# Splitting the constant load, reordering the startup TensorE work, and gathering expert tokens from a three-way bf16 split of the normalised activations

A Trainium2 kernel in raw Bass, reviewed for correctness before it was run.

## The reference

~~~python
import math
import jax, jax.numpy as jnp
from jax import lax
import numpy as np
D_MODEL = 1024
BATCH = 1
SEQ = 256
DEPTH = 1
N_BRANCH = 4
BRANCH_W = D_MODEL // 4
POOL_WINDOWS = (2, 4, 8, 16)
POOL_GROUPS = len(POOL_WINDOWS)
POOL_GW = BRANCH_W // POOL_GROUPS
SG_HEADS = 4
SG_CHUNK = 128
SG_HD = BRANCH_W // SG_HEADS
CONV_WIDTH = 31
ATT_HEADS = 4
ATT_HD = BRANCH_W // ATT_HEADS
ATT_BLOCK = 128
COL_SIZES = (
    BRANCH_W,
    2 * BRANCH_W,
    2 * BRANCH_W,
    BRANCH_W,
    BRANCH_W,
    BRANCH_W,
    ATT_HEADS,
    N_BRANCH * D_MODEL,
)
COL_TOTAL = int(sum(COL_SIZES))
COL_SPLITS = tuple(int(i) for i in np.cumsum(COL_SIZES)[:-1])
N_EXPERTS = 64
TOP_K = 6
N_GROUPS = 8
TOPK_GROUPS = 4
EXPERT_FF = 256
SHARED_FF = 256
ROUTE_SCALE = 2.5
MOE_CHUNK = 128
EPS = 1e-6
N_MOD = 6
kernel_name = "hybrid_pool_sgmlp_conformer_fox_moe_adaln"
def rms_norm(x, g):
    x32 = x.astype(jnp.float32)
    y = x32 * lax.rsqrt(jnp.mean(x32 * x32, axis=-1, keepdims=True) + EPS)
    return (y * g.astype(jnp.float32)).astype(x.dtype)
def layer_norm(x, g, b):
    x32 = x.astype(jnp.float32)
    mu = jnp.mean(x32, axis=-1, keepdims=True)
    var = jnp.mean(jnp.square(x32 - mu), axis=-1, keepdims=True)
    y = (x32 - mu) * lax.rsqrt(var + EPS)
    return (y * g.astype(jnp.float32) + b.astype(jnp.float32)).astype(x.dtype)
def multiscale_pool(u, w_pool, scale):
    B, S, _ = u.shape
    ug = u.reshape(B, S, POOL_GROUPS, POOL_GW).astype(jnp.float32)
    cs = jnp.cumsum(ug, axis=1)
    count = jnp.arange(1, S + 1, dtype=jnp.float32)
    outs = []
    for gi, w in enumerate(POOL_WINDOWS):
        csg = cs[:, :, gi]
        lag = jnp.pad(csg, ((0, 0), (w, 0), (0, 0)))[:, :S]
        mean = (csg - lag) / jnp.minimum(count, float(w))[None, :, None]
        outs.append(mean - ug[:, :, gi])
    pooled = jnp.stack(outs, axis=2)
    y = jnp.einsum('bsgc,gcd->bsgd', pooled, w_pool.astype(jnp.float32)).reshape(B, S, BRANCH_W)
    return (y * scale.astype(jnp.float32)).astype(u.dtype)
def spatial_gating(z, ln_g, ln_b, w_s, b_s):
    B, S, _ = z.shape
    z = jax.nn.gelu(z)
    u, v = jnp.split(z, 2, axis=-1)
    v = layer_norm(v, ln_g, ln_b)
    vb = v.reshape(B, S // SG_CHUNK, SG_CHUNK, SG_HEADS, SG_HD)
    causal = jnp.tril(jnp.ones((SG_CHUNK, SG_CHUNK), dtype=w_s.dtype))
    s = jnp.einsum('hts,bnshc->bnthc', w_s * causal, vb)
    s = s + jnp.transpose(b_s)[None, None, :, :, None]
    return u * s.reshape(B, S, BRANCH_W)
def conformer_conv(z, conv_w, conv_b, ln_g, ln_b):
    a, g = jnp.split(z, 2, axis=-1)
    y = a * jax.nn.sigmoid(g)
    y = lax.conv_general_dilated(
        y, conv_w[:, None, :].astype(y.dtype), window_strides=(1,),
        padding=[(CONV_WIDTH - 1, 0)], dimension_numbers=('NWC', 'WIO', 'NWC'),
        feature_group_count=BRANCH_W) + conv_b
    y = layer_norm(y, ln_g, ln_b)
    return jax.nn.silu(y)
def forgetting_attention(q, k, v, f_logit):
    B, S, H, dh = q.shape
    nb = S // ATT_BLOCK
    log_f = jax.nn.log_sigmoid(f_logit.astype(jnp.float32))
    cum = jnp.cumsum(log_f, axis=1)
    cum_k = jnp.transpose(cum, (0, 2, 1))
    k32 = k.astype(jnp.float32)
    v32 = v.astype(jnp.float32)
    qb = jnp.transpose(q.reshape(B, nb, ATT_BLOCK, H, dh), (1, 0, 2, 3, 4))
    cb = jnp.transpose(cum.reshape(B, nb, ATT_BLOCK, H), (1, 0, 3, 2))
    starts = jnp.arange(nb, dtype=jnp.int32) * ATT_BLOCK
    kpos = jnp.arange(S, dtype=jnp.int32)
    scale = 1.0 / math.sqrt(dh)
    def one_block(args):
        q_blk, c_blk, start = args
        logits = jnp.einsum('bqhd,bkhd->bhqk', q_blk.astype(jnp.float32), k32) * scale
        logits = logits + c_blk[..., None] - cum_k[:, :, None, :]
        qpos = start + jnp.arange(ATT_BLOCK, dtype=jnp.int32)
        mask = kpos[None, :] <= qpos[:, None]
        logits = jnp.where(mask[None, None], logits, -jnp.inf)
        p = jax.nn.softmax(logits, axis=-1)
        return jnp.einsum('bhqk,bkhd->bqhd', p, v32)
    out = lax.map(one_block, (qb, cb, starts))
    out = jnp.transpose(out, (1, 0, 2, 3, 4)).reshape(B, S, H * dh)
    return out.astype(q.dtype)
def mixer_sublayer(h, w_in, b_f, pool_w, pool_scale, sg_ln_g, sg_ln_b, sg_w, sg_b,
                   conv_w, conv_b, conv_ln_g, conv_ln_b, w_branch, w_out):
    B, S, D = h.shape
    proj = jnp.einsum('bsd,dc->bsc', h, w_in)
    z_pool, z_sg, z_conv, q, k, v, f_logit, gate_cols = jnp.split(proj, COL_SPLITS, axis=-1)
    y_a = multiscale_pool(z_pool, pool_w, pool_scale)
    y_b = spatial_gating(z_sg, sg_ln_g, sg_ln_b, sg_w, sg_b)
    y_c = conformer_conv(z_conv, conv_w, conv_b, conv_ln_g, conv_ln_b)
    y_d = forgetting_attention(q.reshape(B, S, ATT_HEADS, ATT_HD),
                               k.reshape(B, S, ATT_HEADS, ATT_HD),
                               v.reshape(B, S, ATT_HEADS, ATT_HD),
                               f_logit + b_f)
    ys = jnp.stack([y_a, y_b, y_c, y_d.astype(y_a.dtype)], axis=2)
    branch = jnp.einsum('bsnc,ncd->bsnd', ys, w_branch)
    gates = jax.nn.sigmoid(gate_cols).reshape(B, S, N_BRANCH, D)
    merged = jnp.sum(gates * branch, axis=2)
    return jnp.einsum('bsd,de->bse', merged, w_out)
def moe_ffn(h, router_w, router_bias, w1, w3, w2, sw1, sw3, sw2):
    B, S, D = h.shape
    T = B * S
    t = h.reshape(T, D)
    scores = jax.nn.sigmoid(jnp.einsum('td,de->te', t, router_w).astype(jnp.float32))
    sel = scores + router_bias.astype(jnp.float32)
    grouped = sel.reshape(T, N_GROUPS, N_EXPERTS // N_GROUPS)
    group_score = jnp.sum(lax.top_k(grouped, 2)[0], axis=-1)
    _, gidx = lax.top_k(group_score, TOPK_GROUPS)
    gmask = jnp.sum(jax.nn.one_hot(gidx, N_GROUPS, dtype=jnp.float32), axis=1) > 0
    emask = jnp.repeat(gmask, N_EXPERTS // N_GROUPS, axis=1)
    _, eidx = lax.top_k(jnp.where(emask, sel, -jnp.inf), TOP_K)
    w = jnp.take_along_axis(scores, eidx, axis=1)
    w = w / jnp.sum(w, axis=-1, keepdims=True) * ROUTE_SCALE
    dense_gates = jnp.sum(jax.nn.one_hot(eidx, N_EXPERTS, dtype=jnp.float32) * w[..., None], axis=1)
    nchunk = T // MOE_CHUNK
    def chunk_fn(args):
        tc, gc = args
        a = jnp.einsum('td,edf->tef', tc, w1)
        b = jnp.einsum('td,edf->tef', tc, w3)
        hid = jax.nn.silu(a) * b * gc[:, :, None].astype(tc.dtype)
        return jnp.einsum('tef,efd->td', hid, w2)
    routed = lax.map(chunk_fn, (t.reshape(nchunk, MOE_CHUNK, D),
                                dense_gates.reshape(nchunk, MOE_CHUNK, N_EXPERTS))).reshape(T, D)
    shared = jnp.einsum('tf,fd->td', jax.nn.silu(t @ sw1) * (t @ sw3), sw2)
    return (routed + shared).reshape(B, S, D)
def setup_inputs(seed: int = 0) -> dict:
    key = jax.random.key(seed)
    ks = jax.random.split(key, 32)
    f32 = jnp.float32
    n = lambda i, shape: jax.random.normal(ks[i], shape, dtype=f32)
    L, D, E = DEPTH, D_MODEL, N_EXPERTS
    return {
        "x": n(0, (BATCH, SEQ, D)),
        "c": n(1, (BATCH, D)),
        "w_in": n(2, (L, D, COL_TOTAL)) * D ** -0.5,
        "b_f": 3.0 + 0.5 * n(3, (L, ATT_HEADS)),
        "pool_w": n(4, (L, POOL_GROUPS, POOL_GW, POOL_GW)) * POOL_GW ** -0.5,
        "pool_scale": 1.0 + 0.1 * n(5, (L, BRANCH_W)),
        "sg_ln_g": 1.0 + 0.1 * n(6, (L, BRANCH_W)),
        "sg_ln_b": 0.02 * n(7, (L, BRANCH_W)),
        "sg_w": n(8, (L, SG_HEADS, SG_CHUNK, SG_CHUNK)) * (0.5 * SG_CHUNK ** -0.5),
        "sg_b": 1.0 + 0.1 * n(9, (L, SG_HEADS, SG_CHUNK)),
        "conv_w": n(10, (L, CONV_WIDTH, BRANCH_W)) * CONV_WIDTH ** -0.5,
        "conv_b": 0.02 * n(11, (L, BRANCH_W)),
        "conv_ln_g": 1.0 + 0.1 * n(12, (L, BRANCH_W)),
        "conv_ln_b": 0.02 * n(13, (L, BRANCH_W)),
        "w_branch": n(14, (L, N_BRANCH, BRANCH_W, D)) * BRANCH_W ** -0.5,
        "w_out": n(15, (L, D, D)) * D ** -0.5,
        "mix_norm_g": 1.0 + 0.1 * n(16, (L, D)),
        "ffn_norm_g": 1.0 + 0.1 * n(17, (L, D)),
        "ada_w": n(18, (L, D, N_MOD * D)) * (0.5 * D ** -0.5),
        "ada_b": 0.02 * n(19, (L, N_MOD * D)),
        "router_w": n(20, (L, D, E)) * D ** -0.5,
        "router_bias": 0.01 * n(21, (L, E)),
        "exp_w1": n(22, (L, E, D, EXPERT_FF)) * D ** -0.5,
        "exp_w3": n(23, (L, E, D, EXPERT_FF)) * D ** -0.5,
        "exp_w2": n(24, (L, E, EXPERT_FF, D)) * EXPERT_FF ** -0.5,
        "shared_w1": n(25, (L, D, SHARED_FF)) * D ** -0.5,
        "shared_w3": n(26, (L, D, SHARED_FF)) * D ** -0.5,
        "shared_w2": n(27, (L, SHARED_FF, D)) * SHARED_FF ** -0.5,
        "final_norm_g": 1.0 + 0.1 * n(28, (D,)),
    }
def reference(x, c, w_in, b_f, pool_w, pool_scale, sg_ln_g, sg_ln_b, sg_w, sg_b,
              conv_w, conv_b, conv_ln_g, conv_ln_b, w_branch, w_out, mix_norm_g, ffn_norm_g,
              ada_w, ada_b, router_w, router_bias, exp_w1, exp_w3, exp_w2,
              shared_w1, shared_w3, shared_w2, final_norm_g):
    B = x.shape[0]
    c_act = jax.nn.silu(c)
    for l in range(DEPTH):
        mod = (c_act @ ada_w[l] + ada_b[l]).reshape(B, N_MOD, D_MODEL)
        shift_m, scale_m, gate_m = mod[:, 0, None], mod[:, 1, None], mod[:, 2, None]
        shift_f, scale_f, gate_f = mod[:, 3, None], mod[:, 4, None], mod[:, 5, None]
        h = rms_norm(x, mix_norm_g[l]) * (1.0 + scale_m) + shift_m
        mix = mixer_sublayer(h, w_in[l], b_f[l], pool_w[l], pool_scale[l], sg_ln_g[l], sg_ln_b[l],
                             sg_w[l], sg_b[l], conv_w[l], conv_b[l], conv_ln_g[l], conv_ln_b[l],
                             w_branch[l], w_out[l])
        x = x + gate_m * mix
        h = rms_norm(x, ffn_norm_g[l]) * (1.0 + scale_f) + shift_f
        ffn = moe_ffn(h, router_w[l], router_bias[l], exp_w1[l], exp_w3[l], exp_w2[l],
                      shared_w1[l], shared_w3[l], shared_w2[l])
        x = x + gate_f * ffn
    return rms_norm(x, final_norm_g)
_drawn_inputs = setup_inputs
def setup_inputs(seed=0):
    import zlib
    import numpy as np
    out = dict(_drawn_inputs(seed))
    spreads = {}
    factors = {'sg_ln_g': 3.095, 'sg_ln_b': 26.535, 'conv_b': 3.527, 'conv_ln_b': 3.761}
    for name, (base, spread) in spreads.items():
        noise = np.random.default_rng([zlib.crc32(name.encode()), seed]).standard_normal(out[name].shape)
        drawn = base * np.exp(spread * noise) if base else spread * noise
        out[name] = __import__('jax').numpy.asarray(drawn.astype(out[name].dtype))
    for name, factor in factors.items():
        out[name] = (out[name] * factor).astype(out[name].dtype)
    return out
~~~

## The kernel before

This version passed the check below.

Parts that the change does not touch are left out, as marked.

~~~python
from contextlib import ExitStack
import concourse.bass as bass
from concourse import mybir
F32 = mybir.dt.float32
I32 = mybir.dt.int32
ALU = mybir.AluOpType
ACT = mybir.ActivationFunctionType
AX = mybir.AxisListType.X
P = 128
D = 1024
T = 256
TB = T // P
KD = D // P
BW = 256
NB = 4
HEADS = 4
HD = BW // HEADS
TAPS = 31
E = 64
TOPK = 6
GROUPS = 8
TOPG = 4
ROUTE_SCALE = 2.5
FF = 256
CAP = 64
PAIRS = E // 2
MAX_PASS = T // CAP
EPS = 1e-6
NEG = -1e30
COL = {"pool": 0, "sg_u": 256, "sg_v": 512, "conv_a": 768, "conv_g": 1024, "q": 1280, "k": 1536,
       "v": 1792, "f": 2048, "gate": 2052}
RING_PAIRS = 2
SLOTS = 6 * RING_PAIRS
UNIT = 2048
MIX = ["conv_g", "conv_a", "q", "k", "v", "sg_v", "sg_u", "pool"]
CONV_AT = 4
LAG = 3
N_GATE = 16
def unit_plan():
    units = [("ada", i) for i in range(8)] + [("mix", i) for i in range(8)]
    for g in range(N_GATE):
        if g % 4 == 3:
            units.append(("branch", g // 4))
        units += [("gate", g), ("ada", 8 + g)]
    units += [("out", i) for i in range(4)] + [("sw1", 0), ("sw3", 0), ("sw2", 0)]
    return units
UNITS = unit_plan()
SLOT = {u: i % SLOTS for i, u in enumerate(UNITS)}
BEFORE = {u: UNITS[i - SLOTS] for i, u in enumerate(UNITS) if i >= SLOTS}
FILLS = {u: i // SLOTS for i, u in enumerate(UNITS)}
CONST = {"ident": 128, "upper": 128, "strict": 128, "ones": 256, "rows4": 128, "mask": 384,
         "inv": 512, "iota": 64, "thr": 3, "bias_sel": 24 * 32}
C_AT, C_W = {}, 0
for _n, _w in CONST.items():
    C_AT[_n] = C_W
    C_W += _w
PARAM = {"c": 8, "mix_g": 8, "pool_scale": 2, "conv_b": 2, "conv_g": 2, "conv_beta": 2,
         "conv_w": 2 * TAPS, "b_f": 1}
P_AT, P_W = {}, 0
for _n, _w in PARAM.items():
    P_AT[_n] = P_W
    P_W += _w
MISC = {"wf": KD * HEADS, "sg_w": HEADS * P, "pool_w": 2 * P, "sg_g": BW, "sg_beta": BW, "sg_bias": 2 * T}
M_AT, M_W = {}, 0
for _n, _w in MISC.items():
    M_AT[_n] = M_W
    M_W += _w
OUT_BANK = [6, 7, 4, 5]
def decoder_layer(nc, a, out):
    with ExitStack() as ctx:
        def sb(name, shape, dt=F32):
            return ctx.enter_context(nc.sbuf_tensor(name, shape, dt))
        def sem(name):
            return ctx.enter_context(nc.semaphore(name))
        def carver(region, size):
            at = [0]
            def carve(*shape, parts=P):
                n = 1
                for d in shape:
                    n *= d
                flat = region[0:parts, at[0]:at[0] + n]
                at[0] += n
                assert at[0] <= size, (at[0], size)
# ... lines 84 to 89 left out
        ring = sb("ring", [P, SLOTS, UNIT])
        const = sb("const", [P, C_W])
        par = sb("par", [P, P_W])
        misc = sb("misc", [P, M_W])
# ... lines 94 to 125 left out
        PAD = TAPS - 1
        PP = 16
        KA = HD + 2
# ... lines 129 to 135 left out
        probT = reg2[:, 0:HEADS * 384].rearrange("p (h t) -> p h t", h=HEADS)
        h2 = reg2[:, :].rearrange("p (b d) -> p b d", b=TB)
        reg3 = sb("reg3", [P, 2 * D])
        c3 = carver(reg3, 2 * D)
        zv, tv, zu, tu = c3(TB, BW), c3(TB, BW), c3(2, T), c3(2, T)
        gate_m, scale_f = reg3[:, 0:D], reg3[:, D:2 * D]
        final_g = scale_f
        reg4 = sb("reg4", [P, 2 * D])
        prob = reg4[:, 0:HEADS * 384].rearrange("p (h t) -> p h t", h=HEADS)
        gate_f, shift_f = reg4[:, 0:D], reg4[:, D:2 * D]
        W5 = 5 * (PP + T)
        reg5 = sb("reg5", [P, W5])
        junk = reg5[:, 0:D]
        c5 = carver(reg5, W5)
        w2s, w4s, w8s = c5(2, PP + T), c5(2, PP + T), c5(PP + T)
        W6 = 8284
        reg6 = sb("reg6", [P, W6])
        c6 = carver(reg6, W6)
        y = c6(NB, 2, T)
        gb = c6(2 * T)
        glu = c6(2, PAD + T)
        conv = c6(2, T)
        sq_c = c6(2, T)
        sig_c = c6(2, T)
        mean_c, rs_c = sig_c[:, 0, :], sig_c[:, 1, :]
        zp = c6(2, PP + T)
        pooled = c6(2, T)
        sig = c6(LAG + 2, 2 * T)
        logit = sig[:, 0:2, 0:384]
        v_sb = sig[:, 2, :].rearrange("p (b c) -> p b c", b=TB)
        fz = sig[0:HEADS, 3:5, :].rearrange("p a t -> p (a t)")[:, 0:3 * T].rearrange("p (r t) -> p r t", r=3)
        c6 = carver(reg6, W6)
        c6(NB * 2 * T + 2 * T)
        take = c6(2, TB, P)
        gtake = c6(2, TB, P)
        xg = c6(2, KD, P)
        turned = c6(2, 4, P)
        y_sb = c6(D)
        c5 = carver(reg5, W5)
        sg1, th, hid = c5(FF), c5(FF), c5(FF)
        c6 = carver(reg6, NB * 2 * T)
        score, sel, gt = c6(TB, E), c6(TB, E), c6(TB, E)
        eq, pre, picked = c6(TB, E), c6(TB, E), c6(TB, E)
        top = c6(TB, GROUPS, 8)
        gs, gt_g, eq_g, pre_g = (c6(TB, GROUPS) for _ in range(4))
        EP = E + 4
        pos = c6(TB, EP)
        gates = c6(TB, EP)
        hid_s = c6(TB, FF)
        c4 = carver(reg4, 2 * D)
        c4(D)
        hidT_s = c4(TB, 2, P)
        bank = [ctx.enter_context(nc.psum_tensor(f"bank{i}", [P, 512], F32)) for i in range(8)]
        B_UNIT = [0, 1]
        B_ADA, B_CAST = 2, 3
        B_OUT = [0, 1, 2, 3]
        B_GATH, B_HID, B_Y = 4, 5, [6, 7]
        landed = [sem(f"landed{s}") for s in range(SLOTS)]
        w13_landed = [sem(f"w13_landed{r}") for r in range(RING_PAIRS)]
        w2_landed = [sem(f"w2_landed{r}") for r in range(RING_PAIRS)]
        w13_used = [sem(f"w13_used{r}") for r in range(RING_PAIRS)]
        w2_used = [sem(f"w2_used{r}") for r in range(RING_PAIRS)]
        names = """x_in const_in par_in ada_b_in misc_in late_in v_step a_step p_step
            final_in c_sig c_rep x_sq x_var x_rstd xn_done xT_done ada_done ada_read vec_done ac_done h_done
            unit_done f_done f_read exp_f cum_done cum_rows  conv_done
            q_done k_done tv_done sigv_done v_var v_rstd vn_done tu_done sigu_done
            sgw_done sg_done sg_y pooled_done pool_mm pool_y zero_done
            csum_done conv_c cvar_done conv_var conv_rstd conv_n conv_sig conv_y
            logits_done logit_done exp_done prob_done pT_done pT_read av_done av_y
            gb_done merged_done branch_done part2_done cast_done cast_read out_mm
            x2_done x2_sq x2_var x2_rstd h2_done h2T_done h2T_read
            sc_mm score_done picked_done rank_done npass_done sh_done sh_sig sh_hid sh_T sh_TT
            take_raw take_built gathered gath_read sig1_done th_done hid_done turn_done turn_read
            y0_done y_read pos_next sum_done x3_done x3_sq x3_var x3_rstd fin_done stored""".split()
        S = {n: sem(n) for n in names}
        unit_read = [sem(f"unit_read{b}") for b in range(2)]
        def cn(name, lo=0, hi=None):
            at = C_AT[name]
            return const[:, at + lo:at + (CONST[name] if hi is None else hi)]
        def pr(name, lo=0, hi=None):
            at = P_AT[name]
            return par[:, at + lo:at + (PARAM[name] if hi is None else hi)]
        ident = cn("ident")
        def unit(u):
            return ring[:, SLOT[u], :]
# ... lines 221 to 227 left out
        def source(u):
            kind, i = u
            if kind == "ada":
                return a["ada_w"][0, :, i * 256:(i + 1) * 256].rearrange("(p k) n -> p k n", k=KD)
            if kind in ("mix", "gate"):
# ... lines 233 to 241 left out
        def used_up(u):
            kind, i = u
            return {"ada": (S["ada_done"], i + 1), "mix": (S["unit_done"], i + 1), "gate": (S["unit_done"], 9 + i),
                    "branch": (S["branch_done"], 4 * i + 4), "out": (S["out_mm"], 4)}[kind]
        w13_src = [a[n][0].rearrange("e (p k) f -> e p (k f)", k=KD) for n in ("exp_w1", "exp_w3")]
# ... lines 247 to 249 left out
        def _(sp):
            sp.dma_start(x_sb[:, :, :], a["x"][0].rearrange("(b p) d -> p b d", p=P)).then_inc(S["x_in"], 16)
            for u in UNITS:
# ... lines 253 to 258 left out
                sp.dma_start(dst, src).then_inc(landed[SLOT[u]], 16)
            sp.wait_ge(S["npass_done"], 1)
            passes = sp.value_load(n_pass[0:1, 0:1], min_val=1, max_val=MAX_PASS)
            with sp.Fori(0, passes) as ps:
# ... lines 263 to 273 left out
                            sp.dma_start(ring[:, 6 * r + 4 + e, :],
                                         w2_src[bass.ds(it * (2 * RING_PAIRS) + (2 * r + e), 1)]
                                         .rearrange("e p n -> (e p) n")).then_inc(w2_landed[r], 16)
            for k in range(4):
                sp.wait_ge(S["fin_done"], k + 1)
                tb, hf = k // 2, k % 2
                sp.dma_start(out[0, tb * P:(tb + 1) * P, hf * 512:(hf + 1) * 512],
                             h2[:, tb, hf * 512:(hf + 1) * 512]).then_inc(S["stored"], 16)
            sp.wait_ge(S["stored"], 64)
        @block.gpsimd
        def _(pool):
            link = linker(pool, S["p_step"])
            pool.dma_start(misc[:, :], a["misc"]).then_inc(S["misc_in"], 16)
            pool.dma_start(router[:, :, :], a["router_w"][0].rearrange("(p k) e -> p k e", k=KD)).then_inc(S["late_in"], 16)
            pool.dma_start(r_bias[:, :], a["router_bias"][0:1, :].partition_broadcast(P)).then_inc(S["late_in"], 16)
            link(pool.memset(glu[:, :, 0:PAD], 0.0))
            def fill(t, value, count):
                pool.memset(t, value).then_inc(S["zero_done"], 1)
                pool.wait_ge(S["zero_done"], count)
            fill(zp[:, :, 0:PP], 0.0, 1)
            pool.wait_ge(S["x_rstd"], 1)
            fill(w2s[:, :, 0:PP], 0.0, 2)
            fill(w4s[:, :, 0:PP], 0.0, 3)
            fill(w8s[:, 0:PP], 0.0, 4)
            pool.wait_ge(S["xT_done"], 2 * KD)
            fill(qa[HD:KA, :, :], 1.0, 5)
            fill(ka[HD:KA, :, :], 1.0, 6)
            pool.wait_ge(S["sg_y"], 1)
            pool.dma_start(scale_f, a["ffn_norm_g"][0:1, :].partition_broadcast(P)).then_inc(S["late_in"], 16)
            pool.wait_ge(S["h2_done"], TB)
            pool.dma_start(final_g, a["final_norm_g"].rearrange("(o d) -> o d", o=1).partition_broadcast(P))\
                .then_inc(S["final_in"], 16)
        @block.scalar
        def _(act):
            link = linker(act, S["a_step"])
            act.dma_start(par[:, :], a["par"]).then_inc(S["par_in"], 16)
            act.dma_start(const[:, :], a["const"]).then_inc(S["const_in"], 16)
            act.dma_start(ada_b[:, :], a["ada_bp"]).then_inc(S["ada_b_in"], 16)
            act.wait_ge(S["par_in"], 16)
            act.activation(csig[:, :], pr("c"), ACT.Sigmoid).then_inc(S["c_sig"], 1)
            act.wait_ge(S["x_in"], 16)
            for tb in range(TB):
                link(act.activation(junk[:, :], x_sb[:, tb, :], ACT.Square, accum_out=ssq[:, tb:tb + 1]))
            act.activation(ssq[:, 2:4], ssq[:, 0:2], ACT.Copy, scale=1.0 / D).then_inc(S["x_sq"], 1)
            act.wait_ge(S["x_var"], 1)
            act.activation(rstd[:, 2:4], rstd[:, 0:2], ACT.Sqrt).then_inc(S["x_rstd"], 1)
            for b in range(4):
                act.wait_ge(S["ada_done"], 2 * b + 2)
                act.activation(part[:, b // 2, (b % 2) * 512:(b % 2 + 1) * 512], bank[b][:, :], ACT.Copy)\
                   .then_inc(S["ada_read"], 1)
            act.wait_ge(S["xT_done"], 2 * KD)
            act.wait_ge(S["ac_done"], 2)
            for k in range(4, KD):
                act.activation(hT[:, k, :], bank[4 + k // 2][:, (k % 2) * 256:(k % 2 + 1) * 256], ACT.Identity,
                               bias=s_c[:, k:k + 1], scale=a_c[:, k:k + 1]).then_inc(S["h_done"], 1)
            def read_unit(i):
# ... lines 330 to 340 left out
            for h in range(HEADS):
                lo = 64 * (h % 2)
                ins = act.activation(qa[0:HD, h, :], ub(2)[lo:lo + HD, (h // 2) * T:(h // 2 + 1) * T], ACT.Copy,
                                     scale=HD ** -0.5)
                ins.then_inc(unit_read[0] if h == HEADS - 1 else S["q_done"], 1)
# ... lines 346 to 363 left out
            def probs_turned(h):
                act.wait_ge(S["pT_done"], h + 1)
                act.activation(probT[:, h, :], bank[4 + h][:, 0:384], ACT.Copy).then_inc(S["pT_read"], 1)
            exps(0)
            exps(1)
# ... lines 369 to 389 left out
            act.wait_ge(S["av_done"], 1)
            act.activation(y[:, 3, :, :].rearrange("p j t -> p (j t)"), bank[4][:, :], ACT.Copy).then_inc(S["av_y"], 1)
            def cast_out(m):
                act.wait_ge(S["cast_done"], m + 1)
# ... lines 394 to 396 left out
                if which != 2:
                    act.activation([gate_m, shift_f, None, gate_f][which][:, cols], bank[B_CAST][:, :], ACT.Copy)\
                       .then_inc(S["cast_read"], 1)
            for g in range(N_GATE):
# ... lines 401 to 403 left out
                act.activation(sig[:, g % (LAG + 2), :], ub(g)[:, :], ACT.Sigmoid).then_inc(unit_read[g % 2], 1)
                if g % 2 == 0 and g:
                    cast_out(g // 2 - 1)
                if g % 2:
                    m = g // 2
                    act.wait_ge(S["ada_done"], 8 + g + 1)
                    if m >= 2:
                        act.wait_ge(S["cast_done"], m - 1)
                    act.activation(part2[:, m % 2, :], bank[B_ADA][:, :], ACT.Copy).then_inc(S["part2_done"], 1)
                if g == CONV_AT:
                    act.wait_ge(S["conv_var"], 1)
# ... lines 415 to 420 left out
                    cols = slice((k % 2) * 512, (k % 2 + 1) * 512)
                    act.wait_ge(S["x2_done"], k + 1)
                    act.activation(junk[:, cols], x_sb[:, tb, cols], ACT.Square, accum_out=ssq[:, 4 + k:5 + k])\
                       .then_inc(S["x2_sq"], 1)
                act.wait_ge(S["x2_var"], tb + 1)
                act.activation(rstd[:, 6 + tb:7 + tb], rstd[:, 4 + tb:5 + tb], ACT.Sqrt).then_inc(S["x2_rstd"], 1)
            for tb in range(TB):
                for q in range(2):
                    act.wait_ge(S["h2T_done"], 2 * tb + q + 1)
                    act.activation(hT[:, 4 * q:4 * q + 4, tb * P:(tb + 1) * P],
                                   bank[OUT_BANK[2 * tb + q]][:, :].rearrange("p (k t) -> p k t", k=4), ACT.Copy)\
                       .then_inc(S["h2T_read"], 1)
            act.wait_ge(S["sc_mm"], 1)
            act.activation(score[:, :, :].rearrange("p b e -> p (b e)"), bank[4][:, 0:TB * E], ACT.Sigmoid)\
               .then_inc(S["score_done"], 1)
            for tb in range(TB):
                act.wait_ge(S["sh_done"], tb + 1)
                act.activation(hid_s[:, tb, :], bank[5 + tb][:, 0:FF], ACT.Sigmoid).then_inc(S["sh_sig"], 1)
            for q in range(2):
                act.wait_ge(S["gathered"], q + 1)
                act.activation(xg[:, 0, 4 * q:4 * q + 4, :].rearrange("p k s -> p (k s)"), bank[B_GATH][:, :], ACT.Copy)\
                   .then_inc(S["gath_read"], 1)
            act.wait_ge(S["sh_T"], 1)
            act.activation(hidT_s[:, :, :, :].rearrange("p b j t -> p (b j t)"), bank[7][:, :], ACT.Copy)\
               .then_inc(S["sh_TT"], 1)
            act.wait_ge(S["npass_done"], 1)
            passes = act.value_load(n_pass[0:1, 0:1], min_val=1, max_val=MAX_PASS)
            with act.Fori(0, passes) as ps:
                with act.Fori(0, PAIRS // RING_PAIRS) as it:
                    for r in range(RING_PAIRS):
                        use = ps * (PAIRS // RING_PAIRS) + it
                        n = use * RING_PAIRS + r
                        nxt = (r + 1) % 2
                        def copy_gathered(q):
                            act.wait_ge(S["gathered"], 2 * n + (3 + q))
                            act.activation(xg[:, nxt, 4 * q:4 * q + 4, :].rearrange("p k s -> p (k s)"),
                                           bank[B_GATH][:, :], ACT.Copy).then_inc(S["gath_read"], 1)
                        copy_gathered(0)
                        act.wait_ge(w13_used[r], use + 2)
                        act.activation(sg1[:, :], bank[B_HID][:, 0:FF], ACT.Sigmoid).then_inc(S["sig1_done"], 1)
                        copy_gathered(1)
                        act.wait_ge(S["turn_done"], n + 1)
                        act.activation(turned[:, r, :, :].rearrange("p k s -> p (k s)"), bank[B_HID][:, :], ACT.Copy)\
                           .then_inc(S["turn_read"], 1)
            for tb in range(TB):
# ... lines 466 to 473 left out
        def _(dve):
# ... lines 475 to 482 left out
            for tb in range(TB):
                dve.tensor_scalar(xn[:, tb, :], x_sb[:, tb, :], rstd[:, 2 + tb:3 + tb], None, ALU.mult)\
                   .then_inc(S["xn_done"], 1)
            dve.wait_ge(S["vec_done"], 1)
            dve.scalar_tensor_tensor(out=a_c[:, :], in0=bank[0][:, KD:2 * KD], scalar=1.0, in1=pr("mix_g"),
                                     op0=ALU.add, op1=ALU.mult).then_inc(S["ac_done"], 1)
            dve.tensor_copy(s_c[:, :], bank[0][:, 0:KD]).then_inc(S["ac_done"], 1)
            dve.wait_ge(S["ac_done"], 2)
            dve.wait_ge(S["xT_done"], 2 * KD)
            for k in range(4):
                dve.tensor_scalar(hT[:, k, :], bank[4 + k // 2][:, (k % 2) * 256:(k % 2 + 1) * 256], a_c[:, k:k + 1],
                                  s_c[:, k:k + 1], ALU.mult, ALU.add).then_inc(S["h_done"], 1)
            dve.wait_ge(S["misc_in"], 16)
            dve.wait_ge(S["const_in"], 16)
            for h in range(HEADS):
                dve.tensor_tensor(sgw[:, h, :], sgw[:, h, :], cn("upper"), ALU.mult).then_inc(S["sgw_done"], 1)
            dve.wait_ge(S["unit_done"], 2)
            dve.wait_ge(unit_read[0], 1)
            dve.wait_ge(S["p_step"], 1)
            dve.tensor_tensor(glu[:, :, PAD:PAD + T], bank[1][:, :].rearrange("p (j t) -> p j t", j=2),
                              sig_c[:, :, :], ALU.mult).then_inc(unit_read[1], 1)
            dve.wait_ge(S["f_done"], 1)
            dve.tensor_scalar(fz[:, 0, :], bank[7][0:HEADS, 0:T], par[0:HEADS, P_AT["b_f"]:P_AT["b_f"] + 1], None,
                              ALU.add).then_inc(S["f_read"], 1)
            dve.wait_ge(S["f_read"], 1)
            dve.scalar_tensor_tensor(out=fz[:, 1, :], in0=fz[:, 0, :], scalar=-1.0, in1=fz[:, 0, :],
                                     op0=ALU.mult, op1=ALU.max).then_inc(S["f_read"], 1)
            dve.wait_ge(S["exp_f"], 1)
            link(dve.scalar_tensor_tensor(out=fz[:, 2, :], in0=fz[:, 0, :], scalar=0.0, in1=fz[:, 1, :],
                                          op0=ALU.min, op1=ALU.subtract))
            dve.tensor_tensor_scan(fz[:, 0, :], const[0:HEADS, C_AT["ones"]:C_AT["ones"] + T], fz[:, 2, :], 0.0,
                                   ALU.mult, ALU.add).then_inc(S["cum_done"], 1)
            dve.wait_ge(S["cum_done"], 1)
# ... lines 516 to 528 left out
            def mask_and_max(h):
                dve.wait_ge(S["logits_done"], h + 1)
                if h >= 2:
                    dve.wait_ge(S["exp_done"], 2 * (h - 1))
                dve.tensor_tensor(logit[:, h % 2, :], bank[4 + h][:, 0:384], cn("mask"), ALU.add)\
                   .then_inc(S["logit_done"], 1)
                dve.wait_ge(S["logit_done"], 3 * h + 1)
# ... lines 536 to 579 left out
            link(dve.tensor_tensor(pooled[64:P, 1, :], pooled[64:P, 1, :], inv[64:P, 1, :], ALU.mult))
            dve.tensor_tensor(pooled[:, :, :], pooled[:, :, :], zp[:, :, PP:], ALU.subtract).then_inc(S["pooled_done"], 1)
            dve.wait_ge(S["v_rstd"], 1)
            for tb in range(TB):
# ... lines 584 to 638 left out
            for tb in range(TB):
# ... lines 640 to 654 left out
                link(dve.scalar_tensor_tensor(out=h2[:, tb, :], in0=x_sb[:, tb, :], scalar=rstd[:, 6 + tb:7 + tb],
                                              in1=scale_f[:, :], op0=ALU.mult, op1=ALU.mult))
                dve.tensor_tensor(h2[:, tb, :], h2[:, tb, :], shift_f[:, :], ALU.add).then_inc(S["h2_done"], 1)
            def pick(vals, n, k, m_gt, m_eq, m_pre):
                for tb in range(TB):
# ... lines 660 to 669 left out
                return dve.tensor_tensor(m_gt, m_gt, m_eq, ALU.add)
            dve.wait_ge(S["score_done"], 1)
            link(dve.tensor_tensor(sel[:, :, :], score[:, :, :], r_bias[:, :].unsqueeze(1).to_broadcast([P, TB, E]), ALU.add))
            for tb in range(TB):
# ... lines 674 to 679 left out
            link(dve.tensor_tensor(sel[:, :, :].rearrange("p b (g i) -> p (b g) i", g=GROUPS),
                                   sel[:, :, :].rearrange("p b (g i) -> p (b g) i", g=GROUPS),
                                   gt_g[:, :, :].rearrange("p b g -> p (b g)").unsqueeze(2).to_broadcast([P, TB * GROUPS, 8]),
                                   ALU.add))
            pick(sel[:, :, :], E, TOPK, picked[:, :, :], eq[:, :, :], pre[:, :, :]).then_inc(S["picked_done"], 1)
            dve.wait_ge(S["picked_done"], 1)
            link(dve.tensor_tensor(gt[:, :, :], score[:, :, :], picked[:, :, :], ALU.mult))
            link(dve.tensor_reduce(wsum[:, :], gt[:, :, :], AX, ALU.add))
# ... lines 688 to 690 left out
            link(dve.tensor_copy(gates[:, :, E:EP], gates[:, :, 0:4]))
            dve.wait_ge(S["rank_done"], 1)
            link(dve.scalar_tensor_tensor(out=pos[:, :, 0:E], in0=bank[4][:, 0:TB * E].rearrange("p (b e) -> p b e", b=TB),
                                          scalar=1.0, in1=picked[:, :, :], op0=ALU.add, op1=ALU.mult))
# ... lines 695 to 698 left out
            link(dve.tensor_reduce(most[:, :], over[:, :], AX, ALU.add))
            dve.tensor_scalar(n_pass[:, :], most[:, :], 1.0, None, ALU.add).then_inc(S["npass_done"], 1)
            iota = cn("iota").unsqueeze(1).to_broadcast([P, 2, CAP])
            def build(b, first, dyn, count):
# ... lines 703 to 716 left out
            for tb in range(TB):
                dve.wait_ge(S["sh_sig"], tb + 1)
                link(dve.tensor_tensor(hid_s[:, tb, :], hid_s[:, tb, :], bank[5 + tb][:, 0:FF], ALU.mult))
                dve.tensor_tensor(hid_s[:, tb, :], hid_s[:, tb, :], bank[5 + tb][:, FF:2 * FF], ALU.mult)\
                   .then_inc(S["sh_hid"], 1)
            link(dve.memset(turned[:, 1, 2:4, :], 0.0))
            dve.memset(y_sb[:, :], 0.0).then_inc(S["y_read"], 2)
# ... lines 724 to 744 left out
            for tb in range(TB):
# ... lines 746 to 758 left out
                dve.wait_ge(S["x3_rstd"], tb + 1)
                for hf in range(2):
                    cols = slice(hf * 512, (hf + 1) * 512)
                    dve.scalar_tensor_tensor(out=h2[:, tb, cols], in0=x_sb[:, tb, cols], scalar=rstd[:, 10 + tb:11 + tb],
                                             in1=final_g[:, cols], op0=ALU.mult, op1=ALU.mult).then_inc(S["fin_done"], 1)
        @block.tensor
        def _(pe):
            def mm(o, lhsT, rhs, start=True, stop=True):
                return pe.matmul(o, lhsT, rhs, start=start, stop=stop, skip_group_check=True)
            def ready(u):
                pe.wait_ge(landed[SLOT[u]], 16 * (FILLS[u] + 1))
            pe.wait_ge(S["const_in"], 16)
            for tb in range(TB):
                pe.wait_ge(S["xn_done"], tb + 1)
                for k in range(KD):
                    pe.transpose(bank[4 + k // 2][:, (k % 2) * T + tb * P:(k % 2) * T + (tb + 1) * P],
                                 xn[:, tb, k::KD],
                                 ident).then_inc(S["xT_done"], 1)
            def ada(i, b):
                u = ("ada", i)
                ready(u)
                w = unit(u).rearrange("p (k n) -> p k n", k=KD)
                cols = slice((i % 2) * 256, (i % 2 + 1) * 256)
                for k in range(KD):
                    q = 32 * (k % 4)
                    mm(bank[b][q:q + 32, cols], crep[:, k, :], w[:, k, :], start=k < 4, stop=k >= 5)
                sel_row = cn("bias_sel", i * 32, (i + 1) * 32)
                mm(bank[b][0:32, cols], sel_row, ada_b[:, :], start=False, stop=True).then_inc(S["ada_done"], 1)
            pe.wait_ge(S["c_rep"], 1)
            pe.wait_ge(S["ada_b_in"], 16)
            for i in range(8):
                ada(i, i // 2)
            pe.wait_ge(S["ada_read"], 4)
            for v in range(2):
                for k in range(KD):
                    ins = mm(bank[0][:, v * KD + k:v * KD + k + 1], part[:, v, k::KD], cn("rows4", 0, 1))
            ins.then_inc(S["vec_done"], 1)
            def begin_unit(i, u):
                ready(u)
                if i >= 2:
                    pe.wait_ge(unit_read[i % 2], i // 2)
                return bank[B_UNIT[i % 2]], unit(u).rearrange("p (k n) -> p k n", k=KD)
            def channels(i, u):
                b, w = begin_unit(i, u)
                for m in range(2):
                    for k in range(KD):
                        ins = mm(b[:, m * T:(m + 1) * T], w[:, k, m * P:(m + 1) * P], hT[:, k, :], k == 0, k == KD - 1)
                ins.then_inc(S["unit_done"], 1)
            def tokens(i, u):
                b, w = begin_unit(i, u)
                for tb in range(TB):
                    for k in range(KD):
                        ins = mm(b[:, tb * BW:(tb + 1) * BW], hT[:, k, tb * P:(tb + 1) * P], w[:, k, :], k == 0, k == KD - 1)
                ins.then_inc(S["unit_done"], 1)
            def logits(h):
                b = bank[4 + h]
                mm(b[:, 0:P], qa[:, h, 0:P], ka[:, h, 0:P])
                mm(b[:, P:P + T], qa[:, h, P:T], ka[:, h, :]).then_inc(S["logits_done"], 1)
            def turn_probs(h):
                pe.wait_ge(S["prob_done"], 2 * h + 2)
                for q in range(3):
                    ins = pe.transpose(bank[4 + h][:, q * P:(q + 1) * P], prob[:, h, q * P:(q + 1) * P], ident)
                ins.then_inc(S["pT_done"], 1)
            pe.wait_ge(S["h_done"], 8)
            channels(0, ("mix", 0))
            channels(1, ("mix", 1))
            pe.wait_ge(S["misc_in"], 16)
            for k in range(KD):
                ins = mm(bank[7][0:HEADS, 0:T], wf[:, k, :], hT[:, k, :], k == 0, k == KD - 1)
            ins.then_inc(S["f_done"], 1)
            channels(2, ("mix", 2))
            channels(3, ("mix", 3))
            tokens(4, ("mix", 4))
            pe.wait_ge(unit_read[0], 2)
            pe.wait_ge(unit_read[1], 2)
            pe.wait_ge(S["cum_rows"], 32)
            for h in range(HEADS):
                logits(h)
            tokens(5, ("mix", 5))
# ... lines 838 to 843 left out
            def attend():
                pe.wait_ge(unit_read[0], 3)
                for h in range(HEADS):
                    pe.wait_ge(S["pT_read"], HEADS if h == 0 else h + 1)
                    lo, c = 64 * (h % 2), (h // 2) * T
                    vh = slice(h * HD, (h + 1) * HD)
                    mm(bank[4][lo:lo + HD, c:c + P], v_sb[:, 0, vh], probT[:, h, 0:P])
                    mm(bank[4][lo:lo + HD, c + P:c + T], v_sb[:, 0, vh], probT[:, h, P:T], True, False)
                    ins = mm(bank[4][lo:lo + HD, c + P:c + T], v_sb[:, 1, vh], probT[:, h, T:T + P], False, True)
                ins.then_inc(S["av_done"], 1)
            def spatial():
                pe.wait_ge(S["vn_done"], TB)
                pe.wait_ge(S["sgw_done"], HEADS)
                for h in range(HEADS):
                    lo, c = 64 * (h % 2), (h // 2) * T
                    for tb in range(TB):
                        ins = mm(bank[5][lo:lo + HD, c + tb * P:c + (tb + 1) * P], zv[:, tb, h * HD:(h + 1) * HD],
                                 sgw[:, h, :])
                ins.then_inc(S["sg_done"], 1)
# ... lines 863 to 871 left out
            def cast(m):
                pe.wait_ge(S["part2_done"], m + 1)
                if m:
                    pe.wait_ge(S["cast_read"], m)
                mm(bank[B_CAST][:, :], cn("rows4"), part2[:, m % 2, :]).then_inc(S["cast_done"], 1)
            def branch(g):
                dc, n = g // 4, g % 4
# ... lines 879 to 933 left out
            for tb in range(TB):
                pe.wait_ge(S["h2_done"], tb + 1)
                for q in range(2):
                    for k in range(4):
                        ins = pe.transpose(bank[OUT_BANK[2 * tb + q]][:, k * P:(k + 1) * P],
                                           h2[:, tb, 4 * q + k::KD], ident)
                    ins.then_inc(S["h2T_done"], 1)
            pe.wait_ge(S["h2T_read"], 4)
            pe.wait_ge(S["late_in"], 48)
            for tb in range(TB):
                for k in range(KD):
                    ins = mm(bank[4][:, tb * E:(tb + 1) * E], hT[:, k, tb * P:(tb + 1) * P], router[:, k, :],
                             k == 0, k == KD - 1)
                    if tb == 0 and k == 0:
                        ins.then_inc(w2_used[0], 1)
            ins.then_inc(S["sc_mm"], 1)
            for u in (("sw1", 0), ("sw3", 0)):
                ready(u)
            lo = SLOT[("sw1", 0)]
            sw13 = ring[:, lo:lo + 2, :].rearrange("p w (k f) -> p w k f", k=KD)
            for tb in range(TB):
                for k in range(KD):
                    ins = mm(bank[5 + tb][:, :].rearrange("p (w f) -> p w f", w=2), hT[:, k, tb * P:(tb + 1) * P],
                             sw13[:, :, k, :], k == 0, k == KD - 1)
                ins.then_inc(S["sh_done"], 1)
            pe.wait_ge(S["picked_done"], 1)
            mm(bank[4][:, 0:E], cn("strict"), picked[:, 0, :]).then_inc(w13_used[1], 1)
            mm(bank[4][:, E:2 * E], cn("ones", 0, P), picked[:, 0, :], True, False)
            mm(bank[4][:, E:2 * E], cn("strict"), picked[:, 1, :], False, True)
            mm(bank[4][:, 2 * E:3 * E], cn("ones", 0, P), picked[:, 0, :], True, False)
            mm(bank[4][:, 2 * E:3 * E], cn("ones", 0, P), picked[:, 1, :], False, True).then_inc(S["rank_done"], 1)
            def gather(b, q):
                for k in range(4):
                    for tb in range(TB):
                        ins = mm(bank[B_GATH][:, k * P:(k + 1) * P], h2[:, tb, 4 * q + k::KD], take[:, b, tb, :],
                                 tb == 0, tb == 1)
                ins.then_inc(S["gathered"], 1)
            pe.wait_ge(S["npass_done"], 1)
            pe.wait_ge(S["take_built"], 2)
            gather(0, 0)
            pe.wait_ge(S["gath_read"], 1)
            gather(0, 1)
            pe.wait_ge(S["sh_hid"], TB)
            for tb in range(TB):
                for j in range(2):
                    ins = pe.transpose(bank[7][:, (2 * tb + j) * P:(2 * tb + j + 1) * P], hid_s[:, tb, j::2], ident)
            ins.then_inc(S["sh_T"], 1)
            ready(("sw2", 0))
            pe.wait_ge(S["sh_TT"], 1)
            for k in range(4):
                tb, hf = k // 2, k % 2
                for j in range(2):
                    ins = mm(bank[B_OUT[k]][:, :], hidT_s[:, tb, j, :],
                             unit(("sw2", 0))[:, j * D + hf * 512:j * D + (hf + 1) * 512], j == 0, False)
            ins.then_inc(w2_used[1], 1)
            def scatter(b, k, stop=False):
                tb, hf = k // 2, k % 2
                return mm(bank[B_OUT[k]][:, :], turned[:, b, 2 + tb, :], y_sb[:, hf * 512:(hf + 1) * 512], False, stop)
            passes = pe.value_load(n_pass[0:1, 0:1], min_val=1, max_val=MAX_PASS)
            with pe.Fori(0, passes) as ps:
                with pe.Fori(0, PAIRS // RING_PAIRS) as it:
                    for r in range(RING_PAIRS):
# ... lines 996 to 1003 left out
                        for k in range(KD):
                            for e in range(2):
                                q = CAP * e
                                ins = mm(bank[B_HID][q:q + CAP, :].rearrange("p (w f) -> p w f", w=2),
                                         xg[:, r, k, q:q + CAP], w13[:, e, :, k, :], k == 0, k == KD - 1)
                        ins.then_inc(w13_used[r], 1)
# ... lines 1010 to 1076 left out
_INS = ["x", "w_in", "w_branch", "w_out", "ffn_norm_g", "ada_w", "router_w", "router_bias", "exp_w1", "exp_w3", "exp_w2",
        "shared_w1", "shared_w3", "shared_w2", "final_norm_g"]
def kernel(**inputs):
# ... lines 1080 to 1089 left out
    aps = {n[:-5]: nc.dram_tensor(n, v.shape, mybir.dt.from_np(v.dtype), kind="ExternalInput").ap()
           for n, v in arrays.items()}
    out = nc.dram_tensor("out_dram", (1, T, D), F32, kind="ExternalOutput").ap()
# ... lines 1093 to 1096 left out
~~~

## The change

The startup path is shortened. Only the constants that the first TensorE work needs are loaded early, the rest follow on the GpSimd queue once four ada units are done, and three ada units run before the x transposes so TensorE does not wait on the norm. The token gather of the expert loop moves from fp32 matmuls to bf16: `h2` is decomposed into three bf16 pieces by ScalarE copies and GpSimd subtractions. The one-hot `take` becomes bf16, and the three products accumulate in fp32 PSUM, which keeps roughly fp32 accuracy. The pieces are placed in regions that are dead by then, and `hidT_s` moves into the upper half of `hT`.

~~~diff
--- before.py
+++ after.py
@@ -2,8 +2,9 @@
 import concourse.bass as bass
 from concourse import mybir
 F32 = mybir.dt.float32
 I32 = mybir.dt.int32
+BF16 = mybir.dt.bfloat16
 ALU = mybir.AluOpType
 ACT = mybir.ActivationFunctionType
 AX = mybir.AxisListType.X
 P = 128
@@ -47,14 +48,15 @@
 UNITS = unit_plan()
 SLOT = {u: i % SLOTS for i, u in enumerate(UNITS)}
 BEFORE = {u: UNITS[i - SLOTS] for i, u in enumerate(UNITS) if i >= SLOTS}
 FILLS = {u: i // SLOTS for i, u in enumerate(UNITS)}
-CONST = {"ident": 128, "upper": 128, "strict": 128, "ones": 256, "rows4": 128, "mask": 384,
-         "inv": 512, "iota": 64, "thr": 3, "bias_sel": 24 * 32}
+CONST = {"ident": 128, "rows4": 128, "bias_sel": 24 * 32, "upper": 128, "strict": 128, "ones": 256,
+         "mask": 384, "inv": 512, "iota": 64, "thr": 3}
 C_AT, C_W = {}, 0
 for _n, _w in CONST.items():
     C_AT[_n] = C_W
     C_W += _w
+C_EARLY = C_AT["upper"]
 PARAM = {"c": 8, "mix_g": 8, "pool_scale": 2, "conv_b": 2, "conv_g": 2, "conv_beta": 2,
          "conv_w": 2 * TAPS, "b_f": 1}
 P_AT, P_W = {}, 0
 for _n, _w in PARAM.items():
@@ -165,9 +167,9 @@
         v_sb = sig[:, 2, :].rearrange("p (b c) -> p b c", b=TB)
         fz = sig[0:HEADS, 3:5, :].rearrange("p a t -> p (a t)")[:, 0:3 * T].rearrange("p (r t) -> p r t", r=3)
         c6 = carver(reg6, W6)
         c6(NB * 2 * T + 2 * T)
-        take = c6(2, TB, P)
+        take = c6(TB * P).bitcast(BF16).rearrange("p (b t s) -> p b t s", b=2, t=TB)
         gtake = c6(2, TB, P)
         xg = c6(2, KD, P)
         turned = c6(2, 4, P)
         y_sb = c6(D)
@@ -181,11 +183,12 @@
         EP = E + 4
         pos = c6(TB, EP)
         gates = c6(TB, EP)
         hid_s = c6(TB, FF)
-        c4 = carver(reg4, 2 * D)
-        c4(D)
-        hidT_s = c4(TB, 2, P)
+        hT_flat = hT[:, :, :].rearrange("p k t -> p (k t)")
+        parts = [r.bitcast(BF16).rearrange("p (b d) -> p b d", b=TB)
+                 for r in (reg3[:, 0:D], reg4[:, D:2 * D], hT_flat[:, 0:D])]
+        hidT_s = hT_flat[:, D:D + 2 * T].rearrange("p (b j t) -> p b j t", b=TB, j=2)
         bank = [ctx.enter_context(nc.psum_tensor(f"bank{i}", [P, 512], F32)) for i in range(8)]
         B_UNIT = [0, 1]
         B_ADA, B_CAST = 2, 3
         B_OUT = [0, 1, 2, 3]
@@ -203,9 +206,9 @@
             csum_done conv_c cvar_done conv_var conv_rstd conv_n conv_sig conv_y
             logits_done logit_done exp_done prob_done pT_done pT_read av_done av_y
             gb_done merged_done branch_done part2_done cast_done cast_read out_mm
             x2_done x2_sq x2_var x2_rstd h2_done h2T_done h2T_read
-            sc_mm score_done picked_done rank_done npass_done sh_done sh_sig sh_hid sh_T sh_TT
+            part_done rest_done sc_mm score_done picked_done rank_done npass_done sh_done sh_sig sh_hid sh_T sh_TT
             take_raw take_built gathered gath_read sig1_done th_done hid_done turn_done turn_read
             y0_done y_read pos_next sum_done x3_done x3_sq x3_var x3_rstd fin_done stored""".split()
         S = {n: sem(n) for n in names}
         unit_read = [sem(f"unit_read{b}") for b in range(2)]
@@ -282,9 +285,11 @@
             sp.wait_ge(S["stored"], 64)
         @block.gpsimd
         def _(pool):
             link = linker(pool, S["p_step"])
+            pool.wait_ge(S["ada_done"], 4)
             pool.dma_start(misc[:, :], a["misc"]).then_inc(S["misc_in"], 16)
+            pool.dma_start(const[:, C_EARLY:], a["const"][:, C_EARLY:]).then_inc(S["misc_in"], 16)
             pool.dma_start(router[:, :, :], a["router_w"][0].rearrange("(p k) e -> p k e", k=KD)).then_inc(S["late_in"], 16)
             pool.dma_start(r_bias[:, :], a["router_bias"][0:1, :].partition_broadcast(P)).then_inc(S["late_in"], 16)
             link(pool.memset(glu[:, :, 0:PAD], 0.0))
             def fill(t, value, count):
@@ -302,13 +307,17 @@
             pool.dma_start(scale_f, a["ffn_norm_g"][0:1, :].partition_broadcast(P)).then_inc(S["late_in"], 16)
             pool.wait_ge(S["h2_done"], TB)
             pool.dma_start(final_g, a["final_norm_g"].rearrange("(o d) -> o d", o=1).partition_broadcast(P))\
                 .then_inc(S["final_in"], 16)
+            pool.wait_ge(S["h2T_done"], 4)
+            for i in range(2):
+                pool.wait_ge(S["part_done"], i + 1)
+                pool.tensor_tensor(h2, h2, parts[i], ALU.subtract).then_inc(S["rest_done"], 1)
         @block.scalar
         def _(act):
             link = linker(act, S["a_step"])
             act.dma_start(par[:, :], a["par"]).then_inc(S["par_in"], 16)
-            act.dma_start(const[:, :], a["const"]).then_inc(S["const_in"], 16)
+            act.dma_start(const[:, 0:C_EARLY], a["const"][:, 0:C_EARLY]).then_inc(S["const_in"], 16)
             act.dma_start(ada_b[:, :], a["ada_bp"]).then_inc(S["ada_b_in"], 16)
             act.wait_ge(S["par_in"], 16)
             act.activation(csig[:, :], pr("c"), ACT.Sigmoid).then_inc(S["c_sig"], 1)
             act.wait_ge(S["x_in"], 16)
@@ -429,14 +438,21 @@
                     act.wait_ge(S["h2T_done"], 2 * tb + q + 1)
                     act.activation(hT[:, 4 * q:4 * q + 4, tb * P:(tb + 1) * P],
                                    bank[OUT_BANK[2 * tb + q]][:, :].rearrange("p (k t) -> p k t", k=4), ACT.Copy)\
                        .then_inc(S["h2T_read"], 1)
+            def h_part(i):
+                act.activation(parts[i], h2, ACT.Copy).then_inc(S["part_done"], 1)
+            h_part(0)
             act.wait_ge(S["sc_mm"], 1)
             act.activation(score[:, :, :].rearrange("p b e -> p (b e)"), bank[4][:, 0:TB * E], ACT.Sigmoid)\
                .then_inc(S["score_done"], 1)
+            act.wait_ge(S["rest_done"], 1)
+            h_part(1)
             for tb in range(TB):
                 act.wait_ge(S["sh_done"], tb + 1)
                 act.activation(hid_s[:, tb, :], bank[5 + tb][:, 0:FF], ACT.Sigmoid).then_inc(S["sh_sig"], 1)
+            act.wait_ge(S["rest_done"], 2)
+            h_part(2)
             for q in range(2):
                 act.wait_ge(S["gathered"], q + 1)
                 act.activation(xg[:, 0, 4 * q:4 * q + 4, :].rearrange("p k s -> p (k s)"), bank[B_GATH][:, :], ACT.Copy)\
                    .then_inc(S["gath_read"], 1)
@@ -491,10 +507,9 @@
             dve.wait_ge(S["xT_done"], 2 * KD)
             for k in range(4):
                 dve.tensor_scalar(hT[:, k, :], bank[4 + k // 2][:, (k % 2) * 256:(k % 2 + 1) * 256], a_c[:, k:k + 1],
                                   s_c[:, k:k + 1], ALU.mult, ALU.add).then_inc(S["h_done"], 1)
-            dve.wait_ge(S["misc_in"], 16)
-            dve.wait_ge(S["const_in"], 16)
+            dve.wait_ge(S["misc_in"], 32)
             for h in range(HEADS):
                 dve.tensor_tensor(sgw[:, h, :], sgw[:, h, :], cn("upper"), ALU.mult).then_inc(S["sgw_done"], 1)
             dve.wait_ge(S["unit_done"], 2)
             dve.wait_ge(unit_read[0], 1)
@@ -767,14 +782,8 @@
                 return pe.matmul(o, lhsT, rhs, start=start, stop=stop, skip_group_check=True)
             def ready(u):
                 pe.wait_ge(landed[SLOT[u]], 16 * (FILLS[u] + 1))
             pe.wait_ge(S["const_in"], 16)
-            for tb in range(TB):
-                pe.wait_ge(S["xn_done"], tb + 1)
-                for k in range(KD):
-                    pe.transpose(bank[4 + k // 2][:, (k % 2) * T + tb * P:(k % 2) * T + (tb + 1) * P],
-                                 xn[:, tb, k::KD],
-                                 ident).then_inc(S["xT_done"], 1)
             def ada(i, b):
                 u = ("ada", i)
                 ready(u)
                 w = unit(u).rearrange("p (k n) -> p k n", k=KD)
@@ -785,9 +794,17 @@
                 sel_row = cn("bias_sel", i * 32, (i + 1) * 32)
                 mm(bank[b][0:32, cols], sel_row, ada_b[:, :], start=False, stop=True).then_inc(S["ada_done"], 1)
             pe.wait_ge(S["c_rep"], 1)
             pe.wait_ge(S["ada_b_in"], 16)
-            for i in range(8):
+            for i in range(3):
+                ada(i, i // 2)
+            for tb in range(TB):
+                pe.wait_ge(S["xn_done"], tb + 1)
+                for k in range(KD):
+                    pe.transpose(bank[4 + k // 2][:, (k % 2) * T + tb * P:(k % 2) * T + (tb + 1) * P],
+                                 xn[:, tb, k::KD],
+                                 ident).then_inc(S["xT_done"], 1)
+            for i in range(3, 8):
                 ada(i, i // 2)
             pe.wait_ge(S["ada_read"], 4)
             for v in range(2):
                 for k in range(KD):
@@ -821,9 +838,9 @@
                 ins.then_inc(S["pT_done"], 1)
             pe.wait_ge(S["h_done"], 8)
             channels(0, ("mix", 0))
             channels(1, ("mix", 1))
-            pe.wait_ge(S["misc_in"], 16)
+            pe.wait_ge(S["misc_in"], 32)
             for k in range(KD):
                 ins = mm(bank[7][0:HEADS, 0:T], wf[:, k, :], hT[:, k, :], k == 0, k == KD - 1)
             ins.then_inc(S["f_done"], 1)
             channels(2, ("mix", 2))
@@ -964,13 +981,15 @@
             mm(bank[4][:, 2 * E:3 * E], cn("ones", 0, P), picked[:, 1, :], False, True).then_inc(S["rank_done"], 1)
             def gather(b, q):
                 for k in range(4):
                     for tb in range(TB):
-                        ins = mm(bank[B_GATH][:, k * P:(k + 1) * P], h2[:, tb, 4 * q + k::KD], take[:, b, tb, :],
-                                 tb == 0, tb == 1)
+                        for i in range(3):
+                            ins = mm(bank[B_GATH][:, k * P:(k + 1) * P], parts[i][:, tb, 4 * q + k::KD],
+                                     take[:, b, tb, :], tb == 0 and i == 0, tb == 1 and i == 2)
                 ins.then_inc(S["gathered"], 1)
             pe.wait_ge(S["npass_done"], 1)
             pe.wait_ge(S["take_built"], 2)
+            pe.wait_ge(S["part_done"], 3)
             gather(0, 0)
             pe.wait_ge(S["gath_read"], 1)
             gather(0, 1)
             pe.wait_ge(S["sh_hid"], TB)
~~~

## The check

The check is the build for the chip, then a run in the instruction-level simulator with its race detector on. The run must end, and the outputs must be finite and agree with the reference within bounds. The ways it can end:

A. it passes
B. a data race: two accesses to the same memory (SBUF, PSUM or DRAM) that nothing orders, a PSUM bank conflict among them
C. a semaphore race: a wait that different increments can meet, or an increment or clear that is not ordered with a wait and can change what the wait sees
D. deadlock or hang: instructions wait on each other for ever, whether the build finds the cycle, the simulator stops, or the run times out
E. NaN or inf turns up in an output or on the way
F. wrong values: finite, but they differ from the reference by more than the check allows
G. a read of memory that was never written or still holds another tile's data, or an access out of bounds
H. the build refuses the kernel: no space, an operand or instruction that the hardware rules do not allow, or a check of the builder such as low-precision accumulation
I. the chip stops the program with an error

## The review, before the run

**The split chain on `h2` (highest risk).** ScalarE reads `h2` and writes `parts[i]`. GpSimd overwrites `h2` in place.
- ScalarE has waited `h2T_done` to 4 before `h_part(0)`. GpSimd waits `h2T_done` 4 as well, so the TensorE transposes of `h2` are finished before the first subtraction.
- Subtraction `i` waits `part_done >= i+1`. `h_part(1)` waits `rest_done` 1 and `h_part(2)` waits `rest_done` 2.
- The second GpSimd subtraction reads what the first wrote. It is ordered through `part_done` 2, which itself follows `rest_done` 1.
- Totals are three `part_done` and two `rest_done`, each from one engine. TensorE waits `part_done` 3 before `gather(0, 0)`, and the pieces stay constant through the loops.
- No visible code needs the old `h2` afterwards. The router and shared expert read `hT`, and the final norm only writes `h2`.

**Reused regions.**
- `parts[0]` is `gate_m`. Its last reader is the x2 update, and ScalarE has waited all four `x2_done`.
- `parts[1]` is `shift_f`. Its last reader carries `h2_done`, which precedes `h2T_done`.
- `final_g` is `reg3[:, D:2*D]` and `gate_f` is `reg4[:, 0:D]`. Neither overlaps a piece.
- `parts[2]` is `hT[:, 0:4, :]`. ScalarE writes it after `sh_done` 2, when TensorE's in-order router and shared matmuls have finished with `hT`.
- `hidT_s` is elements 1024 to 1535 of `hT`. It is written after `sh_T`, is disjoint from `parts[2]`, and has 2·2·128 = 512 elements.

**The carve of `reg6`.** `take` shrinks from 512 to 256 words: 512 bf16, which is 2·2·128. Later buffers move down by 256 words: `gtake` 2816, `xg` 3328, `turned` 5376, `y_sb` 6400 to 7424, below 8284. They still overlie only mixer buffers that died before x2.

**Deadlock.**
- GpSimd waits `ada_done` 4. `ada(3)` now follows the transposes, which need `xn_done`, then `x_rstd`, then `x_var`. No visible link there involves GpSimd.
- ScalarE's square and sqrt work precedes its `ada_done` waits, so its wait for 4 is met.
- In the expert prologue, ScalarE finishes `h_part(2)` before waiting on `gathered`. TensorE reaches the shared matmuls before waiting on `part_done`, so no cycle forms.

**Constants.**
- `C_EARLY` is 128 + 128 + 768 = 1024. Before its `misc_in` wait, TensorE uses only `ident`, `rows4` and `bias_sel`.
- The late columns `upper`, `ones`, `mask`, `inv`, `iota` and `thr` serve VectorE, and `strict` and `ones` serve TensorE. Both engines wait `misc_in` 32, the sum of two DMAs, so a partial count cannot pass.
- Offsets come from `C_AT`. The host packing is not shown and must follow the same table.

**PSUM.** The ada units use banks 0–3 and the transposes banks 4–7. ScalarE reads bank 0 after two ada units and bank 1 after four, when TensorE has left that bank. In `gather`, start falls only on `tb == 0 and i == 0` and stop on `tb == 1 and i == 2`. The four column groups run one after another, so a later start clears bits of finished groups only. The Trainium skill's PSUM page says such a start clears bits and not data.

**Dtypes and operands.** Both gather operands are bf16 and the output is fp32. The weight slice has step 8 and 128 columns. An odd bf16 start is legal under the element-alignment rule on the skill's SBUF page. GpSimd touches only SBUF. The mixed fp32/bf16 subtraction is plain elementwise work.

**Numerics.** Each subtraction is exact in fp32, and three 8-bit significands recover about 24 bits. `take` is 0 or 1, exact in bf16, and each gathered slot has at most one token. Routing still uses fp32 `hT`.

**Least trusted.** The width-changing `bitcast` views and the unseen `build`, which now writes bf16 `take`, deserve the least trust, followed by the host order of constants. A compare into bf16 and a multiply into fp32 `gtake` should both be legal.

Chances: A 86%, B 3%, C 1%, D 2%, E 1%, F 3%, G 1%, H 3%, I 0%.
Forecast: A.

## The result

The version passed the check.

## Which parts matter

Each of these was run through the same check:

- the change without its part at lines 286 to 310 (from `pool.dma_start(misc[:, :], a["misc"]).then_inc(S["misc_in"], 16)`) of the kernel before: deadlocked ("DeadlockException: Deadlock detected! / simulate(): machine quiescent with 44 timeline(s) still parked — deadlock: /   core 0 I-1403: parked on DeviceAcquire { device: Engine { engine: PE, component: WAIT_STAGE }, role: OTHER, parts: DeviceParts { mask: 65535, mode: 0 } }")
- the change without its part at lines 433 to 439 (from `act.wait_ge(S["sc_mm"], 1)`) of the kernel before: deadlocked ("DeadlockException: Deadlock detected! / simulate(): machine quiescent with 47 timeline(s) still parked — deadlock: /   core 0 I-1100: parked on SemWait { wait: SyncWait { sync_type: semaphore, id: 211, ant_name: Some("sig1_done"), wait_mode: sem_ge_reg, wait_value: None, wait_reg: Some("DVE_tmp_1097") }, receive_overhead_ns: 7 }")
- the change without its part at lines 495 to 789 (from `dve.wait_ge(S["misc_in"], 16)`) of the kernel before: read memory that it had not written, or went out of bounds ("RuntimeError: Attempt to read data for sbuf tensor const (id: 7) accessed memory that's uninitialized")

## Why

**The late constants.** `C_EARLY` is 128 + 128 + 768 = 1024. The ScalarE DMA that raises `const_in` therefore delivers only `ident`, `rows4` and `bias_sel`. The rest arrive with a second GpSimd DMA that raises `misc_in`, so two DMAs of 16 each make 32. VectorE and TensorE both wait for 32, which is the full sum, so neither DMA alone can pass the wait.

Two of the runs decide this.
- Without the part at lines 495 to 789, VectorE keeps `dve.wait_ge(S["misc_in"], 16)` and `dve.wait_ge(S["const_in"], 16)`. Neither covers the late columns, and its next instruction reads `cn("upper")`. The run stopped on an uninitialised read of `const`. That part also holds the TensorE reorder, so the run does not test the reorder by itself.
- Without the part at lines 286 to 310, the second DMA is gone, and ScalarE loads all of `const` under `const_in` again, so no column is missing and the counts alone are at fault. `misc_in` can reach only 16, while VectorE waits for 32 before the `sgw` multiply and TensorE waits for 32 before the `wf` matmuls. The run deadlocked with PE among the parked timelines. The two missing subtractions would have blocked `rest_done` later in any case.

**The three-piece chain.** ScalarE copies a piece and raises `part_done`. GpSimd subtracts it and raises `rest_done`. ScalarE waits for that before the next copy. The counts are 3 and 2, and `pe.wait_ge(S["part_done"], 3)` stands before `gather(0, 0)`. GpSimd's `pool.wait_ge(S["h2T_done"], 4)` keeps the first in-place subtraction behind the transposes that read `h2`, as does ScalarE's own wait for 4 ahead of `h_part(0)`.

The run without lines 433 to 439 removes every `h_part` call. In code order, TensorE then stops at `part_done` before the first gather. ScalarE waits for `gathered` in its prologue, and VectorE waits in the loop for `sig1_done`, which ScalarE would raise only after that prologue. The printed wait on `sig1_done` is the end of this chain.

**No cycle.** ScalarE needs `sh_done` 2 before `h_part(2)`. TensorE raises it in the shared matmuls, which stand before its `part_done` wait. At startup, `ada(3)` stands after the transposes. These need `xn_done`, and no visible step leading to it waits for GpSimd, so GpSimd's wait for `ada_done` 4 is met.

**Reused memory.** `parts[2]` is the first 1024 words of `hT`. ScalarE writes it after `sh_done` 2, behind TensorE's last router and shared matmul on `hT`. Placed before that loop, the copy could overwrite `hT` while TensorE's shared matmuls still read it (not run). `hidT_s` used to start at word D of `reg4`, exactly where `parts[1]` now lies. Left there, its write after `sh_T` would have damaged `parts[1]` for the gathers in the loop (not run). Its new place, words 1024 to 1535 of `hT`, is disjoint from `parts[2]`.

**Numerics.** Each remainder is exact in fp32. Three bf16 pieces hold about 24 significant bits, and `take` holds only 0 and 1. Start falls once per column group, at `tb == 0 and i == 0`, and stop once at the end, so six products accumulate. With start left at `tb == 0`, each later piece of the first block would replace the one before it (not run).

**Not settled.** The error margin is not printed. The bodies of `build` and of the host packing are left out. No run isolates the bf16 `take`, the move of `hidT_s` or the `ada_done` wait.

## On a chip

The pass says nothing about whether startup or the gather became faster, and no timing is shown. The Trainium skill's SBUF page says that a GpSimd instruction reading SBUF can block against a VectorE instruction with two SBUF inputs, so the two whole-`h2` subtractions may delay routing work on a chip, or be delayed by it.

## The review in hindsight

The forecast was right. The deciding steps were the count "Both engines wait `misc_in` 32, the sum of two DMAs, so a partial count cannot pass" and the handshake total "three `part_done` and two `rest_done`". The runs with a part left out broke on these two couplings: an uninitialised read of `const` with the old waits, and deadlocks when the second DMA or the copies were missing. The placement argument, that "TensorE reaches the shared matmuls before waiting on `part_done`", closed the cycle that looked possible in the expert prologue. The review located `hidT_s` correctly but did not say that its old place is the new `parts[1]`, which is the reason the move was needed. No run shows a step of it to be wrong.

## What to carry to other kernels

When one load is split in two, follow every reader of the second half to a wait for the full new count; here the old waits gave an uninitialised read, and a wait for 32 with only 16 supplied gave a deadlock. When engines pass one buffer back and forth in place, count both semaphores to their totals and place each wait in code order against the work that the other side must finish first. Treat producer, wait and consumer as one unit, since each of the three removals shown broke the run.
